# A change to a kernel

A Trainium2 kernel in Tile. Each change is traced through the code before it is run; then its result is given, and at the end why.

## The inputs

From the reference program:

~~~python
D_MODEL = 1024
BATCH = 1
SEQ = 512
DEPTH = 2
N_RET_HEADS = 4
RET_HEAD_DIM = 128
RET_WIDTH = N_RET_HEADS * RET_HEAD_DIM
POOL_WINDOWS = (2, 4, 8, 16)
POOL_GROUP_DIM = 128
POOL_WIDTH = len(POOL_WINDOWS) * POOL_GROUP_DIM
MIX_WIDTH = RET_WIDTH + POOL_WIDTH
IN_WIDTH = 4 * RET_WIDTH + POOL_WIDTH
CHUNK = 128
ROPE_BASE = 10000.0
CONV_WIDTH = 31
D_FF = -(-8 * D_MODEL // (3 * 256)) * 256
EPS = 1e-6
N_EVEN = (DEPTH + 1) // 2
N_ODD = DEPTH // 2
kernel_name = "retention_pool_conformer_hybrid"
_drawn_inputs = setup_inputs
def setup_inputs(seed: int = 0) -> dict:
    key = jax.random.key(seed)
    ks = jax.random.split(key, 24)
    f32 = jnp.float32
    def dense(k, shape, fan_in):
        return jax.random.normal(k, shape, f32) * (fan_in ** -0.5)
    def gain(k, shape):
        return 1.0 + 0.05 * jax.random.normal(k, shape, f32)
    def bias(k, shape):
        return 0.01 * jax.random.normal(k, shape, f32)
    return {
        "x": jax.random.normal(ks[0], (BATCH, SEQ, D_MODEL), f32),
        "positions": jnp.broadcast_to(jnp.arange(SEQ, dtype=jnp.int32), (BATCH, SEQ)),
        "mixer_norm_g": gain(ks[1], (DEPTH, D_MODEL)),
        "ffn_norm_g": gain(ks[2], (DEPTH, D_MODEL)),
        "final_norm_g": gain(ks[3], (D_MODEL,)),
        "ret_w_in": dense(ks[4], (N_EVEN, D_MODEL, IN_WIDTH), D_MODEL),
        "ret_norm_g": gain(ks[5], (N_EVEN, RET_WIDTH)),
        "pool_w": dense(ks[6], (N_EVEN, len(POOL_WINDOWS), POOL_GROUP_DIM, POOL_GROUP_DIM), POOL_GROUP_DIM),
        "pool_scale": gain(ks[7], (N_EVEN, POOL_WIDTH)),
        "mix_w_out": dense(ks[8], (N_EVEN, MIX_WIDTH, D_MODEL), MIX_WIDTH),
        "conv_w_pw1": dense(ks[9], (N_ODD, D_MODEL, 2 * D_MODEL), D_MODEL),
        "conv_b_pw1": bias(ks[10], (N_ODD, 2 * D_MODEL)),
        "conv_w_dw": dense(ks[11], (N_ODD, CONV_WIDTH, D_MODEL), CONV_WIDTH),
        "conv_b_dw": bias(ks[12], (N_ODD, D_MODEL)),
        "conv_ln_g": gain(ks[13], (N_ODD, D_MODEL)),
        "conv_ln_b": bias(ks[14], (N_ODD, D_MODEL)),
        "conv_w_pw2": dense(ks[15], (N_ODD, D_MODEL, D_MODEL), D_MODEL),
        "conv_b_pw2": bias(ks[16], (N_ODD, D_MODEL)),
        "ffn_w_gate": dense(ks[17], (DEPTH, D_MODEL, D_FF), D_MODEL),
        "ffn_w_up": dense(ks[18], (DEPTH, D_MODEL, D_FF), D_MODEL),
        "ffn_w_down": dense(ks[19], (DEPTH, D_FF, D_MODEL), D_FF),
    }
def setup_inputs(seed=0):
    import zlib
    import numpy as np
    out = dict(_drawn_inputs(seed))
    spreads = {}
    factors = {'ret_norm_g': 2.747,
     'conv_b_pw1': 8.0,
     'conv_b_dw': 6.593,
     'conv_ln_b': 22.095,
     'conv_b_pw2': 8.0,
     'pool_scale': 2.719,
     'conv_ln_g': 3.551}
    for name, (base, spread) in spreads.items():
        noise = np.random.default_rng([zlib.crc32(name.encode()), seed]).standard_normal(out[name].shape)
        drawn = base * np.exp(spread * noise) if base else spread * noise
        out[name] = __import__('jax').numpy.asarray(drawn.astype(out[name].dtype))
    for name, factor in factors.items():
        out[name] = (out[name] * factor).astype(out[name].dtype)
    return out
~~~

## The kernel

This version passes the check below. Parts that the changes do not touch are left out, as marked.

~~~python
from contextlib import ExitStack
import numpy as np
import concourse.bass as bass
import concourse.tile as tile
from concourse import mybir
from concourse._compat import with_exitstack
F32 = mybir.dt.float32
F32R = mybir.dt.float32r
I32 = mybir.dt.int32
AF = mybir.ActivationFunctionType
ALU = mybir.AluOpType
PSUM = bass.MemoryType.PSUM
P = 128
D = 1024
S = 512
KT = D // P
NT = S // P
H = 4
DFF = 2816
FT = DFF // P
FH = FT // 2
CW = 31
EPS = 1e-6
CHUNK = 2048
AHEAD = 1
WARM = 10
FULL = slice(0, S)
NDVE = 2
HALVES = (slice(0, S // 2), slice(S // 2, S))
_VEC = {}
# ... lines 31 to 35 left out
NVEC = _at
_CON = {}
# ... lines 38 to 41 left out
NCON = _at
TWO_PI = 6.283185307179586476925286766559
S1 = 2048.0
MAGIC = 12582912.0
# ... lines 46 to 51 left out
    for _ in range(n):
# ... lines 53 to 65 left out
def trunk(ctx: ExitStack, tc: tile.TileContext, a: dict):
    nc = tc.nc
    const = ctx.enter_context(tc.tile_pool(name="const", bufs=1))
    res = ctx.enter_context(tc.tile_pool(name="res", bufs=1))
    wp = ctx.enter_context(tc.tile_pool(name="wp", bufs=AHEAD + 1))
    xp = ctx.enter_context(tc.tile_pool(name="xp", bufs=1))
    wk = ctx.enter_context(tc.tile_pool(name="wk", bufs=2))
    sm = ctx.enter_context(tc.tile_pool(name="sm", bufs=2))
    pmm = ctx.enter_context(tc.tile_pool(name="pmm", bufs=3, space=PSUM))
    paux = ctx.enter_context(tc.tile_pool(name="paux", bufs=2, space=PSUM))
    vec = const.tile([P, NVEC], F32, name="vec")
    con = const.tile([P, NCON], F32, name="con")
    vg = const.tile([P, KT], F32, name="vg")
    def V(name, i=0, n=1):
        o, _ = _VEC[name]
        return vec[:, o + i:o + i + n]
    def C(name, i=0, n=None):
        o, w = _CON[name]
        return con[:, o + i:o + i + (w if n is None else n)]
    warm = sm.tile([P, 1], F32, tag="warm", name="warm", bufs=1)
# ... lines 86 to 89 left out
    ones = C("ones")
    zero = wk.tile([P, S], mybir.dt.bfloat16, tag="act", name="zero")
    nc.vector.memset(zero, 0.0)
    idle = paux.tile([P, S], F32, tag="aux", name="ps_idle")
    for _ in range(WARM):
# ... lines 95 to 103 left out
        for half in range(2):
# ... lines 105 to 109 left out
    def start_load():
        i = state["started"]
        if i >= len(plan):
            return
        state["started"] += 1
        name, j, kt, c = plan[i]
        raw = wp.tile([P, CHUNK], F32, tag="wr", name=f"wr{i}", bufs=AHEAD + 1)
        if i == 0:
            for k in range(KT):
                s = slice(k * c, (k + 1) * c)
                nc.sync.dma_start(X[:, k, :], xT[k])
                nc.sync.dma_start(raw[:, s], a[name][j][:, s])
            nc.sync.dma_start(con, a["con"])
        else:
            pieces = 4 if i == 1 else 1
            step = kt * c // pieces
            for k in range(pieces):
                s = slice(k * step, (k + 1) * step)
                nc.sync.dma_start(raw[:, s], a[name][j][:, s])
        raws[i] = raw
    def split_load(pieces=1):
        i = state["next"]
        if i >= len(plan):
            return
        if i not in raws:
            start_load()
        state["next"] += 1
        name, j, kt, c = plan[i]
        n = kt * c
        raw = raws.pop(i)
        wh = wp.tile([P, CHUNK], F32R, tag="wh", name=f"wh{i}")
        wl = wp.tile([P, CHUNK], F32R, tag="wl", name=f"wl{i}")
        ready[(name, j)] = (wh[:, :n].rearrange("p (k c) -> p k c", c=c),
                            wl[:, :n].rearrange("p (k c) -> p k c", c=c))
        pieces = KT if i == 0 else 4 if i == 1 else pieces
        step = n // pieces
        for k in range(pieces):
            s = slice(k * step, (k + 1) * step)
            nc.scalar.copy(wh[:, s], raw[:, s])
            nc.vector.tensor_tensor(wl[:, s], raw[:, s], wh[:, s].bitcast(F32), ALU.subtract)
            if i == 0:
                norm_input(k, vg[:, k:k + 1], None, xin)
            yield
    def chunk(name, j, ahead=AHEAD):
        i = state["used"]
        assert plan[i][:2] == (name, j), (plan[i], name, j)
        state["used"] += 1
        while state["next"] <= min(i + ahead, len(plan) - 1):
            for _ in split_load():
                pass
        return ready.pop((name, j))
    def mm3(out, wh, wl, xh, xl, start, stop):
        nc.tensor.matmul(out, lhsT=wh, rhs=xh, start=start, stop=False)
        nc.tensor.matmul(out, lhsT=wh, rhs=xl, start=False, stop=False)
        nc.tensor.matmul(out, lhsT=wl, rhs=xh, start=False, stop=stop)
    def feature_major(ps, wh, wl, xh, xl, cols=FULL, between={}):
        for k in range(KT):
            if k in between:
                between[k]()
            for i in range(2):
                c = slice(i * P, (i + 1) * P)
                mm3(ps[:, i, cols], wh[:, k, c], wl[:, k, c], xh[k][:, cols], xl[k][:, cols], k == 0, k == KT - 1)
    def split_scaled(h, l, src, scale):
        nc.scalar.activation(h, src, AF.Identity, scale=scale)
        nc.vector.scalar_tensor_tensor(l, src, scale, h.bitcast(F32), ALU.mult, ALU.subtract)
    def split(h, l, src):
        nc.scalar.copy(h, src)
        nc.vector.tensor_tensor(l, src, h.bitcast(F32), ALU.subtract)
    X = res.tile([P, KT, S], F32, name="X")
    xT = a["xT"].rearrange("(k p) s -> k p s", p=P)
    xin = None
    xgh = [None] * KT
    xgl = [None] * KT
    def norm_input(k, gain, acc, pool=None):
        pool = pool or xp
        xgh[k] = pool.tile([P, S], F32R, tag=f"xgh{k}", name=f"xgh{k}")
        xgl[k] = pool.tile([P, S], F32R, tag=f"xgl{k}", name=f"xgl{k}")
        split_scaled(xgh[k], xgl[k], X[:, k, :], gain)
        if acc is not None:
            square(k, acc)
    def square(k, acc):
        if k == 0:
            nc.scalar.activation(acc, X[:, 0, :], AF.Square)
        else:
            sq = wk.tile([P, S], F32, tag="sq", name=f"sq{k}")
            nc.scalar.activation(sq, X[:, k, :], AF.Square)
            nc.vector.tensor_tensor(acc, acc, sq, ALU.add)
    def rsqrt(v, n, tag):
        y = sm.tile([P, n], F32, tag=f"rs_y{tag}", name="rs_y")
        t = sm.tile([P, n], F32, tag=f"rs_t{tag}", name="rs_t")
        hv = sm.tile([P, n], F32, tag=f"rs_h{tag}", name="rs_h")
        half = sm.tile([P, n], I32, tag=f"rs_i{tag}", name="rs_i")
        nc.vector.tensor_single_scalar(half, v.bitcast(I32), 1, ALU.logical_shift_right)
        nc.vector.tensor_scalar(y.bitcast(I32), half, -1.0, float(0x5F3759DF), ALU.mult, ALU.add)
        nc.vector.tensor_scalar_mul(hv, v, -0.5)
        for _ in range(3):
            nc.vector.tensor_tensor(t, y, y, ALU.mult)
            nc.vector.tensor_tensor(t, t, hv, ALU.mult)
            nc.vector.scalar_tensor_tensor(y, t, 1.5, y, ALU.add, ALU.mult)
        return y
    def token_sums(acc, cols=FULL):
        ps = paux.tile([P, S], F32, tag="aux", name="ps_ms")
        n = (cols.stop - cols.start) // P
        for t in range(n):
            at = cols.start + t * P
            nc.tensor.matmul(ps[:, t:t + 1], lhsT=acc[:, at:at + P], rhs=ones, start=True, stop=True)
        return ps[:, :n]
    def spread(v, name, out=None):
        n = v.shape[1]
        ps = paux.tile([P, S], F32, tag="aux", name=f"ps_{name}")
        for t in range(n):
            nc.tensor.matmul(ps[:, t * P:(t + 1) * P], lhsT=v[:, t:t + 1].to_broadcast([P, P]),
                             rhs=ident, start=True, stop=True)
        if out is None:
            out = wk.tile([P, n * P], F32, tag=f"bc_{name}", name=f"bc_{name}", bufs=1)
        nc.scalar.copy(out, ps[:, :n * P])
        return out
    def inv_rms(acc, cols=FULL, out=None):
        ps = token_sums(acc, cols)
        n = ps.shape[1]
        v = sm.tile([P, n], F32, tag=f"ms{n}", name="ms")
        nc.vector.tensor_scalar(v, ps, 1.0 / D, EPS, ALU.mult, ALU.add)
        r = rsqrt(v, n, f"a{n}")
        return r, spread(r, "rms", out)
    def new_acc():
        return wk.tile([P, S], F32, tag="acc", name="acc", bufs=1)
    def pair(name):
        return pmm.tile([P, 2, S], F32, tag="mm", name=name)
    def add_residual(j, ps, gain=None, acc=None, bias=None):
        xx = X[:, 2 * j:2 * j + 2, :]
        if bias is None:
            nc.vector.tensor_tensor(xx, ps, xx, ALU.add)
        else:
            for i in range(2):
                nc.vector.scalar_tensor_tensor(X[:, 2 * j + i, :], ps[:, i, :], bias(2 * j + i),
                                               X[:, 2 * j + i, :], ALU.add, ALU.add)
        if acc is not None:
            for i in range(2):
# ... lines 248 to 250 left out
                else:
                    square(k, acc)
    def both(ap):
        return ap.unsqueeze(1).to_broadcast([P, 2, S])
    def mixer():
        nonlocal xin
        with ExitStack() as m:
            mx = m.enter_context(tc.tile_pool(name="mx", bufs=1, reuse_waits="tile"))
            xin = mx
            acc = new_acc()
            wh0, wl0 = chunk("w_qk", 0)
            HP, HS = P // 2, S // 2
            posi = mx.tile([P, HS], I32, tag="u", name="posi")
            for i in range(2):
                nc.sync.dma_start(posi[i * HP:(i + 1) * HP], a["pos"][i * HS:(i + 1) * HS].partition_broadcast(HP))
            nc.sync.dma_start(vec, a["vec"])
            qk = [xp.tile([P, S], F32, tag=f"xgh{i}", name=f"qk{i}") for i in range(8)]
            pss = [pair("ps_qk0")]
            feature_major(pss[0], wh0, wl0, xgh, xgl)
            for k in range(KT):
                square(k, acc)
            rtok, rb = inv_rms(acc)
            ang = mx.tile([P, HS], F32, tag="win", name="ang", bufs=2)
            kq = mx.tile([P, HS], F32, tag="win", name="kq", bufs=2)
            cosr = mx.tile([P, S], F32, name="cosr")
            sinr = mx.tile([P, S], F32, name="sinr")
            nc.vector.tensor_copy(ang, posi)
            nc.vector.tensor_scalar_mul(ang, ang, C("invf"))
            for scale, bits, n in ((S1, 5, 10), (1.0, 12, 4)):
                nc.vector.tensor_scalar(kq, ang, 1.0 / (TWO_PI * scale), MAGIC, ALU.mult, ALU.add)
                nc.vector.tensor_scalar_sub(kq, kq, MAGIC)
                for c in _parts(bits, n):
                    nc.vector.scalar_tensor_tensor(ang, kq, -c * scale, ang, ALU.mult, ALU.add)
            nc.vector.tensor_scalar(ang, ang, 3.1415925, -3.1415925, ALU.min, ALU.max)
            nc.scalar.activation(kq, ang, AF.Abs)
            nc.vector.tensor_scalar(kq, kq, -1.0, TWO_PI / 4, ALU.mult, ALU.add)
            for src in range(2):
                ps_, ts_ = slice(src * HP, (src + 1) * HP), slice(src * HS, (src + 1) * HS)
                for dst in range(2):
                    pd = slice(dst * HP, (dst + 1) * HP)
                    nc.scalar.activation(cosr[pd, ts_], kq[ps_], AF.Sin)
                    nc.scalar.activation(sinr[pd, ts_], ang[ps_], AF.Sin, scale=1.0 - 2.0 * dst)
            nc.vector.tensor_tensor(cosr, cosr, rb, ALU.mult)
            nc.vector.tensor_tensor(sinr, sinr, rb, ALU.mult)
            for j in range(4):
                if j:
                    pss.append(pair(f"ps_qk{j}"))
                    feature_major(pss[j], *chunk("w_qk", j), xgh, xgl)
                for i in range(2):
                    q = qk[2 * j + i]
                    b = wk.tile([P, S], F32, tag="act", name="rot")
                    nc.vector.tensor_tensor(q, pss[j][:, i, :], cosr, ALU.mult)
                    nc.vector.tensor_tensor(b[:HP], pss[j][HP:, i, :], sinr[HP:], ALU.mult)
                    nc.vector.tensor_tensor(b[HP:], pss[j][:HP, i, :], sinr[:HP], ALU.mult)
                    nc.vector.tensor_tensor(q, q, b, ALU.add)
            dec = mx.tile([P, H, S], F32, name="dec")
            nc.sync.dma_start(dec, a["dec"].rearrange("h p s -> p h s"))
            pw = wk.tile([P, 4, P], F32, tag="gu", name="pw")
            pwh = mx.tile([P, 4, P], F32R, name="pwh")
            pwl = mx.tile([P, 4, P], F32R, name="pwl")
            nc.sync.dma_start(pw, a["pool_w"].rearrange("g c d -> c g d"))
            split(pwh, pwl, pw)
            mh = [None] * KT
            ml = [None] * KT
            for g in range(4):
                mh[4 + g] = mx.tile([P, S], F32R, name=f"mh{4 + g}")
                ml[4 + g] = mx.tile([P, S], F32R, name=f"ml{4 + g}")
            def pool_group(gi, ps):
                w = (2, 4, 8, 16)[gi]
                u = mx.tile([P, 16 + S], F32, tag="u", name="u")
# ... lines 321 to 323 left out
                while d < w:
                    nxt = mx.tile([P, 16 + S], F32, tag="win", name="win", bufs=2)
# ... lines 326 to 328 left out
                y = wk.tile([P, S], F32, tag="act", name="y")
# ... lines 330 to 332 left out
                yh = mx.tile([P, S], F32R, tag="yh", name="yh")
                yl = mx.tile([P, S], F32R, tag="yl", name="yl")
                split(yh, yl, y)
                po = paux.tile([P, S], F32, tag="aux", name=f"ps_p{gi}")
# ... lines 337 to 361 left out
            v = [xp.tile([P, S], F32, tag=f"xgl{t}", name=f"v{t}") for t in range(NT)]
            token_major("v", lambda t, ps: nc.vector.tensor_scalar_mul(v[t], ps, rtok[:, t:t + 1]))
            pos_ = [pair(f"ps_o{i}") for i in range(2)]
            for h in range(H):
                sT = []
                for j in range(NT):
                    n = S - j * P
                    ps = paux.tile([P, S], F32, tag="aux", name=f"ps_s{h}{j}")
                    nc.tensor.matmul(ps[:, :n], lhsT=qk[4 + h][:, j * P:(j + 1) * P], rhs=qk[h][:, j * P:],
                                     start=True, stop=True)
                    s = mx.tile([P, n], F32, tag=f"sT{j}", name=f"sT{h}{j}", bufs=2)
# ... lines 373 to 379 left out
            ret = [xp.tile([P, S], F32, tag=f"xgl{t}", name=f"ret{t}") for t in range(NT)]
            st = sm.tile([P, NT * H, 6], F32, name="st", bufs=1)
            ag = sm.tile([P, NT * H, 2], F32, name="ag", bufs=1)
# ... lines 383 to 391 left out
            var = sm.tile([P, NT * H], F32, name="var", bufs=1)
# ... lines 393 to 398 left out
            def gate(t, ps):
                sg = xp.tile([P, S], F32, tag=f"xgl{4 + t}", name=f"sg{t}")
                nc.scalar.activation(sg, ps, AF.Silu, scale=rtok[:, t:t + 1])
                nc.vector.tensor_tensor(ret[t], ret[t], sg, ALU.mult)
            token_major("g", gate)
            acc = new_acc()
            for j2 in range(2):
                ws = [chunk("w_o", 2 * j2 + jj) for jj in range(2)]
                pss = [pair(f"ps_wo{2 * j2 + jj}") for jj in range(2)]
                for ks in ((4, 5, 6, 7), (0, 1, 2, 3)):
                    for jj in range(2):
                        wh, wl = ws[jj]
                        for k in ks:
                            if mh[k] is None:
                                pt = paux.tile([P, S], F32, tag="aux", name=f"ps_t{k}")
                                for t in range(NT):
                                    nc.tensor.transpose(pt[:, t * P:(t + 1) * P], ret[t][:, k * P:(k + 1) * P], ident)
                                mh[k] = mx.tile([P, S], F32R, tag=f"xgh{k}", name=f"mh{k}")
                                ml[k] = mx.tile([P, S], F32R, tag=f"xgl{k}", name=f"ml{k}")
                                split_scaled(mh[k], ml[k], pt, V("ret_g", k))
                            for i in range(2):
                                mm3(pss[jj][:, i, :], wh[:, k, i * P:(i + 1) * P], wl[:, k, i * P:(i + 1) * P],
                                    mh[k], ml[k], k == 4, k == 3)
                for jj in range(2):
                    add_residual(2 * j2 + jj, pss[jj], lambda k: V("ffn_g", k), acc)
            return acc
    def ffn(layer, acc, gain):
        with tc.tile_pool(name=f"hp{layer}", bufs=FH + 2, reuse_waits="tile") as hp:
            return ffn_in(layer, acc, gain, hp)
    def ffn_in(layer, acc, gain, hp):
        nacc = rb = None
        for half in range(2):
            hh, hl = [], []
            for f in range(FH):
                wh, wl = chunk(f"w_gu{layer}", half * FH + f)
                ps = pair(f"ps_gu{f}")
                feature_major(ps, wh, wl, xgh, xgl)
                if rb is None:
                    _, rb = inv_rms(acc)
                t = wk.tile([P, 2, S], F32, tag="gu", name="gu")
                s = wk.tile([P, S], F32, tag="act", name="act")
                nc.vector.tensor_tensor(t, ps, both(rb), ALU.mult)
                nc.scalar.activation(s, t[:, 0, :], AF.Silu)
                nc.vector.tensor_tensor(s, s, t[:, 1, :], ALU.mult)
                hh.append(hp.tile([P, S], F32R, tag="hh", name=f"hh{f}"))
                hl.append(hp.tile([P, S], F32R, tag="hl", name=f"hl{f}"))
                split(hh[f], hl[f], s)
            if half:
                nacc = new_acc()
            for j in range(3 if gain is None and half else 4):
                ps = pair(f"ps_dn{j}")
                for i in range(2):
                    down(ps, i, *chunk(f"w_dn{layer}", half * 8 + 2 * j + i), hh, hl)
                add_residual(j, ps, gain, nacc)
        if gain is None:
            finish(hh, hl, nacc)
        return nacc
    def down(ps, i, wh, wl, hh, hl, cols=FULL, between={}):
        for f in range(FH):
            if f in between:
                between[f]()
            mm3(ps[:, i, cols], wh[:, f, :], wl[:, f, :], hh[f][:, cols], hl[f][:, cols], f == 0, f == FH - 1)
    def finish(hh, hl, acc):
        A, B = HALVES
        for k in range(6):
            nc.scalar.activation(X[:, k, :], X[:, k, :], AF.Identity, scale=V("fin_g", k))
        ps = pair("ps_dn3")
        pts, stats = {}, {}
        def tail_add(i, cols):
            x = X[:, 6 + i, cols]
            nc.vector.tensor_tensor(x, ps[:, i, cols], x, ALU.add)
            sq = wk.tile([P, S // 2], F32, tag="sq", name="sqf")
            nc.scalar.activation(sq, x, AF.Square)
            nc.vector.tensor_scalar_mul(x, x, V("fin_g", 6 + i))
            return sq
        def turn(t, ks):
            if t not in pts:
                pts[t] = pair(f"ps_x{t}")
            for k in ks:
                nc.tensor.transpose(pts[t][:, k // 4, k % 4 * P:(k % 4 + 1) * P], X[:, k, t * P:(t + 1) * P], ident)
        def sums(cols, sqs):
            ps_ = stats[cols.start] = paux.tile([P, S], F32, tag="aux", name="ps_fs")
            for t in range(2):
                for n, src in enumerate([acc[:, cols]] + sqs):
                    nc.tensor.matmul(ps_[:, t:t + 1], lhsT=src[:, t * P:(t + 1) * P], rhs=ones,
                                     start=n == 0, stop=n == len(sqs))
        def scale_rows(cols):
            v = sm.tile([P, 2], F32, tag="ms2", name="ms")
            nc.vector.tensor_scalar(v, stats[cols.start][:, :2], 1.0 / D, EPS, ALU.mult, ALU.add)
            r = rsqrt(v, 2, "a2")
            for t in range(2):
                at = cols.start // P + t
                o = [wk.tile([P, S], F32, tag=g, name="o") for g in ("gu", "act")]
                nc.scalar.mul(o[0], pts[at][:, 0, :], r[:, t:t + 1])
                nc.vector.tensor_scalar_mul(o[1], pts[at][:, 1, :], r[:, t:t + 1])
                for i, q in enumerate((nc.scalar, nc.sync)):
                    q.dma_start(a["out"][at * P:(at + 1) * P, i * S:(i + 1) * S], o[i])
        w6 = chunk("w_dn1", 14)
        w7 = chunk("w_dn1", 15)
# ... lines 498 to 501 left out
        def at3():
            sums(A, [s6, s7])
            turn(0, range(8))
        def at6():
            turn(1, range(8))
# ... lines 507 to 515 left out
    def conv(acc):
        with ExitStack() as m:
            cx = m.enter_context(tc.tile_pool(name="cx", bufs=1, reuse_waits="tile"))
            cw = m.enter_context(tc.tile_pool(name="cw", bufs=2, reuse_waits="tile"))
            W = CW + S
            HS = S // 2
            rb = None
            d = cx.tile([P, KT, S], F32, name="d")
            zl = cx.tile([P, KT, S], F32R, name="zl")
            zh = cx.tile([P, KT, S], F32R, name="zh")
            dsum = new_acc()
            mus = cx.tile([P, S], F32, name="mus")
            lrs = cx.tile([P, S], F32, name="lrs")
            us, Rs, dgs = {}, {}, {}
            def gated(j, ps, cols):
                n = cols.stop - cols.start
                if j not in us:
                    us[j] = cw.tile([P, W], F32, tag="uv" if j < NDVE else "u", name=f"u{j}")
                    nc.vector.memset(us[j][:, :CW], 0.0)
                t = wk.tile([P, 2, n], F32, tag="gu", name="gu")
                s = wk.tile([P, n], F32, tag="act", name="act")
                nc.vector.tensor_tensor(t, ps[:, :, cols], rb[:, cols].unsqueeze(1).to_broadcast([P, 2, n]), ALU.mult)
                nc.scalar.activation(s, t[:, 1, :], AF.Sigmoid, bias=V("b_pw1", 8 + j))
                nc.vector.scalar_tensor_tensor(us[j][:, CW + cols.start:CW + cols.stop], t[:, 0, :], V("b_pw1", j), s,
                                               ALU.add, ALU.mult)
                if j < NDVE:
                    return
                if j not in Rs:
                    Rs[j] = cw.tile([P, 4, 28 + S], F32, tag="R", name=f"R{j}")
                    dgs[j] = cw.tile([P, 4, 8, 32], F32, tag="dg", name=f"dg{j}")
                    nc.gpsimd.tensor_tensor(
                        dgs[j].rearrange("p i g c -> p (i g) c"),
                        V("dw", 32 * j, 32).unsqueeze(2).to_broadcast([P, 32, 32]),
                        C("mask32").unsqueeze(1).to_broadcast([P, 32, 32]), ALU.mult)
                lo, hi = cols.start + 28 if cols.start else 0, cols.stop + 28
                for q in range(4):
                    nc.sync.dma_start(Rs[j][32 * q:32 * q + 32, :, lo:hi],
                                      us[j][:, q + lo:q + hi])
            def conv_tile(j, cols, between={}):
                if j < NDVE:
                    o = d[:, j, cols]
                    for q in range(CW):
                        at = slice(1 + q + cols.start, 1 + q + cols.stop)
                        if q == 0:
                            nc.vector.tensor_scalar(o, us[j][:, at], V("dwc", CW * j), V("b_dw", j), ALU.mult, ALU.add)
                        else:
                            nc.vector.scalar_tensor_tensor(o, us[j][:, at], V("dwc", CW * j + q), o, ALU.mult, ALU.add)
                else:
                    ps = paux.tile([P, S], F32, tag="aux", name=f"ps_c{j}")
                    n = cols.stop - cols.start
                    for g in range(8):
                        if g in between:
                            between[g]()
                        for i in range(4):
                            nc.tensor.matmul(ps[32 * i:32 * i + 32, :n], lhsT=dgs[j][:, i, g, :],
                                             rhs=Rs[j][:, i, 4 * g + cols.start:4 * g + cols.stop],
                                             start=g == 0, stop=g == 7, skip_group_check=True)
                    return ps[:, :n]
            def product(j, ps, w, cols, between={}):
                nonlocal rb
                feature_major(ps, *w, xgh, xgl, cols, between)
                if rb is None:
                    _, rb = inv_rms(acc)
            NP = KT - 3
            s1 = dsum
            s2 = cx.tile([P, S], F32, name="s2")
            piv = mus
            def bias_tile(j, ps):
                nc.scalar.activation(d[:, j, :], ps, AF.Identity, bias=V("b_dw", j))
            def first_sums(j):
                if j == 0:
                    nc.vector.tensor_copy(dsum, d[:, 0, :])
                else:
                    nc.vector.tensor_tensor(dsum, dsum, d[:, j, :], ALU.add)
            def second_sums(j, cols):
                sq = s2 if j == 0 else wk.tile([P, cols.stop - cols.start], F32, tag="sq", name="sqc")
                nc.scalar.activation(sq, d[:, j, cols], AF.Square)
                if j:
                    nc.vector.tensor_tensor(s2[:, cols], s2[:, cols], sq, ALU.add)
            def pivot_tile(j, ps, cols):
                dj = d[:, j, cols]
                nc.vector.scalar_tensor_tensor(dj, ps, V("b_dw", j), piv[:, cols], ALU.add, ALU.subtract)
                nc.vector.tensor_tensor(s1[:, cols], s1[:, cols], dj, ALU.add)
                second_sums(j, cols)
            def two(ap):
                return ap.unsqueeze(1).to_broadcast([P, 2, HS])
            def stats(cols):
                p1, p2 = token_sums(s1, cols), token_sums(s2, cols)
                mean = sm.tile([P, 2], F32, tag="lm", name="mean", bufs=1)
                var = sm.tile([P, 2], F32, tag="lv", name="var", bufs=1)
                t = sm.tile([P, 2], F32, tag="lt", name="msq", bufs=1)
                nc.vector.tensor_scalar_mul(mean, p1, 1.0 / D)
                nc.vector.tensor_scalar(var, p2, 1.0 / D, EPS, ALU.mult, ALU.add)
                nc.vector.tensor_tensor(t, mean, mean, ALU.mult)
                nc.vector.tensor_tensor(var, var, t, ALU.subtract)
                return mean, rsqrt(var, 2, "a2")
            def centre(cols):
                for j in range(0, KT, 2):
                    dj = d[:, j:j + 2, cols]
                    nc.vector.tensor_tensor(dj, dj, two(mus[:, cols]), ALU.subtract)
            def swish(cols, between={}):
                for j in range(0, KT, 2):
                    if j in between:
                        between[j]()
                    dj = d[:, j:j + 2, cols]
                    nc.vector.tensor_tensor(dj, dj, two(lrs[:, cols]), ALU.mult)
                    for i in (j, j + 1):
                        nc.scalar.activation(d[:, i, cols], d[:, i, cols], AF.Silu, scale=V("ln_g", i), bias=V("ln_b", i))
                    if j:
                        split_z(j - 2, cols)
                split_z(KT - 2, cols)
            def split_z(j, cols):
                dj = d[:, j:j + 2, cols]
                nc.vector.tensor_copy(zh[:, j:j + 2, cols], dj)
                nc.vector.tensor_tensor(zl[:, j:j + 2, cols], dj, zh[:, j:j + 2, cols].bitcast(F32), ALU.subtract)
            for j in range(KT - 2):
                ps = pair(f"ps_pw{j}")
                product(j, ps, chunk("w_pw1", j), FULL)
                gated(j, ps, FULL)
                if j > NDVE:
                    bias_tile(j - 1, conv_tile(j - 1, FULL))
            for j in range(NDVE):
                conv_tile(j, FULL)
            for j in range(NP):
                first_sums(j)
            A, B = HALVES
            zhs = [zh[:, k, :] for k in range(KT)]
            zls = [zl[:, k, :] for k in range(KT)]
            row = {}
            def pivot():
                v = sm.tile([P, NT], F32, tag="lp", name="piv", bufs=1)
                nc.vector.tensor_scalar_mul(v, token_sums(dsum), 1.0 / (NP * P))
                row["piv"] = v
            def note(name, f, *args):
                row[name] = f(*args)
            with tc.manual_schedule(engines={mybir.EngineType.PE, mybir.EngineType.DVE, mybir.EngineType.Activation,
                                             mybir.EngineType.SP}):
                p6, p7 = [pair(f"ps_pw{j}") for j in (6, 7)]
                w6 = chunk("w_pw1", 6)
                start_load()
                product(6, p6, w6, A, {4: pivot, 7: lambda: spread(row["piv"], "mu", piv)})
                gated(6, p6, A)
                nc.vector.scalar_tensor_tensor(s1, piv, -float(NP), dsum, ALU.mult, ALU.add)
                for j in range(NP):
                    nc.vector.tensor_tensor(d[:, j, :], d[:, j, :], piv, ALU.subtract)
                    second_sums(j, FULL)
                c5 = conv_tile(5, FULL)
                w7 = chunk("w_pw1", 7, 0)
                product(7, p7, w7, A)
                start_load()
                pivot_tile(5, c5, FULL)
                gated(7, p7, A)
                product(6, p6, w6, B)
                c6 = conv_tile(6, A)
                gated(6, p6, B)
                for _ in split_load():
                    pass
                pivot_tile(6, c6, A)
                product(7, p7, w7, B)
                gated(7, p7, B)
                warm = sm.tile([P, 1], F32, tag="warm", name="warm2", bufs=1)
                nc.scalar.activation(warm, ones, AF.Silu)
                load = split_load(2)
                next(load)
                pivot_tile(7, conv_tile(7, A), A)
                c6 = conv_tile(6, B, {4: lambda: note("A", stats, A)})
                pivot_tile(6, c6, B)
                c7 = conv_tile(7, B, {0: lambda: spread(row["A"][0], "mu", mus[:, A]),
                                      2: lambda: spread(row["A"][1], "lrs", lrs[:, A])})
                centre(A)
                swish(A, {4: lambda: pivot_tile(7, c7, B)})
                w0 = chunk("w_pw2", 0, 0)
                w1 = chunk("w_pw2", 1, 0)
                q0, q1 = [pair(f"ps_p2{j}") for j in range(2)]
                feature_major(q0, *w0, zhs, zls, A, {4: lambda: note("B", stats, B),
                                                     7: lambda: spread(row["B"][0], "mu", mus[:, B])})
                next(load)
                centre(B)
                feature_major(q1, *w1, zhs, zls, A, {3: lambda: spread(row["B"][1], "lrs", lrs[:, B])})
                swish(B)
                feature_major(q0, *w0, zhs, zls, B)
                feature_major(q1, *w1, zhs, zls, B)
            nacc = new_acc()
            for j in range(4):
                ps = (q0, q1)[j] if j < 2 else pair(f"ps_p2{j}")
                if j >= 2:
                    feature_major(ps, *chunk("w_pw2", j), zhs, zls)
                add_residual(j, ps, lambda k: V("ffn_g", 8 + k), nacc, bias=lambda k: V("b_pw2", k))
            return nacc
    acc = mixer()
    acc = ffn(0, acc, lambda k: V("mix_g", 8 + k))
    acc = conv(acc)
    acc = ffn(1, acc, None)
def _chunks(w, cols, kt=None):
    K, M = w.shape
    kt = K // P if kt is None else kt
    n = K // (kt * P)
    a = w.reshape(n, kt, P, M // cols, cols).transpose(0, 3, 2, 1, 4)
    return np.ascontiguousarray(a).reshape(n * (M // cols), P, kt * cols)
def _paired(a, b):
    K, M = a.shape
    return np.stack([a.reshape(K, M // P, P), b.reshape(K, M // P, P)], 2).reshape(K, 2 * M)
def _cols(v):
    return np.asarray(v).reshape(-1, P).T
def _constants():
# ... lines 721 to 726 left out
    half = P // 2
    inv = f(10000.0) ** (-np.arange(half, dtype=f) / f(half))
    con[:, _CON["invf"][0]] = np.tile(inv.astype(f), 2)
# ... lines 730 to 737 left out
def kernel(**inputs):
# ... lines 739 to 767 left out
    for name, v in ins.items():
        v = np.ascontiguousarray(v)
        arrays[f"in_{name}"] = v
        args[name] = nc.dram_tensor(f"in_{name}", v.shape, mybir.dt.from_np(v.dtype), kind="ExternalInput").ap()
    args["out"] = nc.dram_tensor("out_0", (S, D), F32, kind="ExternalOutput").ap()
# ... lines 773 to 777 left out
~~~

## The check

Each version is built for the chip and then run in the instruction-level simulator with its race detector on. The run must end, and the outputs must be finite and agree with the reference within bounds. A version can fail by a data race, a semaphore race, a deadlock, NaN or inf, wrong values, a read of memory that it has not written, or a refusal by the build. The simulator fills memory that was never written with NaN and refuses most reads of bytes that still belong to an earlier tile. Tile gives a tile its slot at its first write; tiles of one tag take their slots in the order in which the code first writes them, while other ready work may be reordered; a deadlock over slots is found when the kernel is built.

## Change 1, to the kernel above

~~~diff
--- before.py
+++ after.py
@@ -162,8 +162,8 @@
         nc.tensor.matmul(out, lhsT=wh, rhs=xh, start=start, stop=False)
         nc.tensor.matmul(out, lhsT=wh, rhs=xl, start=False, stop=False)
         nc.tensor.matmul(out, lhsT=wl, rhs=xh, start=False, stop=stop)
-    def feature_major(ps, wh, wl, xh, xl, cols=FULL, between={}):
-        for k in range(KT):
+    def feature_major(ps, wh, wl, xh, xl, cols=FULL, between={}, ks=range(KT)):
+        for k in ks:
             if k in between:
                 between[k]()
             for i in range(2):
@@ -224,13 +224,10 @@
             out = wk.tile([P, n * P], F32, tag=f"bc_{name}", name=f"bc_{name}", bufs=1)
         nc.scalar.copy(out, ps[:, :n * P])
         return out
-    def inv_rms(acc, cols=FULL, out=None):
-        ps = token_sums(acc, cols)
-        n = ps.shape[1]
-        v = sm.tile([P, n], F32, tag=f"ms{n}", name="ms")
-        nc.vector.tensor_scalar(v, ps, 1.0 / D, EPS, ALU.mult, ALU.add)
-        r = rsqrt(v, n, f"a{n}")
-        return r, spread(r, "rms", out)
+    def inv_rms(acc):
+        v = sm.tile([P, NT], F32, tag="ms", name="ms")
+        nc.vector.tensor_scalar(v, token_sums(acc), 1.0 / D, EPS, ALU.mult, ALU.add)
+        return rsqrt(v, NT, "a4")
     def new_acc():
         return wk.tile([P, S], F32, tag="acc", name="acc", bufs=1)
     def pair(name):
@@ -269,7 +266,12 @@
             feature_major(pss[0], wh0, wl0, xgh, xgl)
             for k in range(KT):
                 square(k, acc)
-            rtok, rb = inv_rms(acc)
+            rtok = inv_rms(acc)
+            pss.append(pair("ps_qk1"))
+            row = {}
+            feature_major(pss[1], *chunk("w_qk", 1), xgh, xgl,
+                          between={5: lambda: row.update(rb=spread(rtok, "rms"))})
+            rb = row["rb"]
             ang = mx.tile([P, HS], F32, tag="win", name="ang", bufs=2)
             kq = mx.tile([P, HS], F32, tag="win", name="kq", bufs=2)
             cosr = mx.tile([P, S], F32, name="cosr")
@@ -289,19 +291,20 @@
                 for dst in range(2):
                     pd = slice(dst * HP, (dst + 1) * HP)
                     nc.scalar.activation(cosr[pd, ts_], kq[ps_], AF.Sin)
-                    nc.scalar.activation(sinr[pd, ts_], ang[ps_], AF.Sin, scale=1.0 - 2.0 * dst)
+                    nc.scalar.activation(sinr[pd, ts_], ang[ps_], AF.Sin, scale=2.0 * dst - 1.0)
             nc.vector.tensor_tensor(cosr, cosr, rb, ALU.mult)
             nc.vector.tensor_tensor(sinr, sinr, rb, ALU.mult)
             for j in range(4):
-                if j:
+                if j > 1:
                     pss.append(pair(f"ps_qk{j}"))
                     feature_major(pss[j], *chunk("w_qk", j), xgh, xgl)
                 for i in range(2):
                     q = qk[2 * j + i]
                     b = wk.tile([P, S], F32, tag="act", name="rot")
+                    nc.scalar.copy(b[:HP], pss[j][HP:, i, :])
+                    nc.scalar.copy(b[HP:], pss[j][:HP, i, :])
                     nc.vector.tensor_tensor(q, pss[j][:, i, :], cosr, ALU.mult)
-                    nc.vector.tensor_tensor(b[:HP], pss[j][HP:, i, :], sinr[HP:], ALU.mult)
-                    nc.vector.tensor_tensor(b[HP:], pss[j][:HP, i, :], sinr[:HP], ALU.mult)
+                    nc.vector.tensor_tensor(b, b, sinr, ALU.mult)
                     nc.vector.tensor_tensor(q, q, b, ALU.add)
             dec = mx.tile([P, H, S], F32, name="dec")
             nc.sync.dma_start(dec, a["dec"].rearrange("h p s -> p h s"))
@@ -426,23 +429,30 @@
         with tc.tile_pool(name=f"hp{layer}", bufs=FH + 2, reuse_waits="tile") as hp:
             return ffn_in(layer, acc, gain, hp)
     def ffn_in(layer, acc, gain, hp):
-        nacc = rb = None
+        nacc = None
+        row = {}
         for half in range(2):
             hh, hl = [], []
+            def hidden(ps):
+                t = wk.tile([P, 2, S], F32, tag="gu", name="gu")
+                s = wk.tile([P, S], F32, tag="act", name="act")
+                nc.vector.tensor_tensor(t, ps, both(row["rb"]), ALU.mult)
+                nc.scalar.activation(s, t[:, 0, :], AF.Silu)
+                nc.vector.tensor_tensor(s, s, t[:, 1, :], ALU.mult)
+                hh.append(hp.tile([P, S], F32R, tag="hh", name=f"hh{len(hh)}"))
+                hl.append(hp.tile([P, S], F32R, tag="hl", name=f"hl{len(hl)}"))
+                split(hh[-1], hl[-1], s)
+            pss = []
             for f in range(FH):
                 wh, wl = chunk(f"w_gu{layer}", half * FH + f)
-                ps = pair(f"ps_gu{f}")
-                feature_major(ps, wh, wl, xgh, xgl)
-                if rb is None:
-                    _, rb = inv_rms(acc)
-                t = wk.tile([P, 2, S], F32, tag="gu", name="gu")
-                s = wk.tile([P, S], F32, tag="act", name="act")
-                nc.vector.tensor_tensor(t, ps, both(rb), ALU.mult)
-                nc.scalar.activation(s, t[:, 0, :], AF.Silu)
-                nc.vector.tensor_tensor(s, s, t[:, 1, :], ALU.mult)
-                hh.append(hp.tile([P, S], F32R, tag="hh", name=f"hh{f}"))
-                hl.append(hp.tile([P, S], F32R, tag="hl", name=f"hl{f}"))
-                split(hh[f], hl[f], s)
+                pss.append(pair(f"ps_gu{f}"))
+                late = {}
+                if not half and f == 1:
+                    r = inv_rms(acc)
+                    late = {5: lambda: row.update(rb=spread(r, "rms"))}
+                feature_major(pss[-1], wh, wl, xgh, xgl, between=late)
+                while pss and row:
+                    hidden(pss.pop(0))
             if half:
                 nacc = new_acc()
             for j in range(3 if gain is None and half else 4):
@@ -519,7 +529,6 @@
             cw = m.enter_context(tc.tile_pool(name="cw", bufs=2, reuse_waits="tile"))
             W = CW + S
             HS = S // 2
-            rb = None
             d = cx.tile([P, KT, S], F32, name="d")
             zl = cx.tile([P, KT, S], F32R, name="zl")
             zh = cx.tile([P, KT, S], F32R, name="zh")
@@ -527,7 +536,7 @@
             mus = cx.tile([P, S], F32, name="mus")
             lrs = cx.tile([P, S], F32, name="lrs")
             us, Rs, dgs = {}, {}, {}
-            def gated(j, ps, cols):
+            def gated(j, ps, cols, between=lambda: None):
                 n = cols.stop - cols.start
                 if j not in us:
                     us[j] = cw.tile([P, W], F32, tag="uv" if j < NDVE else "u", name=f"u{j}")
@@ -536,6 +545,7 @@
                 s = wk.tile([P, n], F32, tag="act", name="act")
                 nc.vector.tensor_tensor(t, ps[:, :, cols], rb[:, cols].unsqueeze(1).to_broadcast([P, 2, n]), ALU.mult)
                 nc.scalar.activation(s, t[:, 1, :], AF.Sigmoid, bias=V("b_pw1", 8 + j))
+                between()
                 nc.vector.scalar_tensor_tensor(us[j][:, CW + cols.start:CW + cols.stop], t[:, 0, :], V("b_pw1", j), s,
                                                ALU.add, ALU.mult)
                 if j < NDVE:
@@ -571,26 +581,16 @@
                                              rhs=Rs[j][:, i, 4 * g + cols.start:4 * g + cols.stop],
                                              start=g == 0, stop=g == 7, skip_group_check=True)
                     return ps[:, :n]
-            def product(j, ps, w, cols, between={}):
-                nonlocal rb
-                feature_major(ps, *w, xgh, xgl, cols, between)
-                if rb is None:
-                    _, rb = inv_rms(acc)
-            NP = KT - 3
+            PV = (NDVE, NDVE + 1)
             s1 = dsum
             s2 = cx.tile([P, S], F32, name="s2")
             piv = mus
             def bias_tile(j, ps):
                 nc.scalar.activation(d[:, j, :], ps, AF.Identity, bias=V("b_dw", j))
-            def first_sums(j):
-                if j == 0:
-                    nc.vector.tensor_copy(dsum, d[:, 0, :])
-                else:
-                    nc.vector.tensor_tensor(dsum, dsum, d[:, j, :], ALU.add)
             def second_sums(j, cols):
-                sq = s2 if j == 0 else wk.tile([P, cols.stop - cols.start], F32, tag="sq", name="sqc")
+                sq = s2 if j == PV[0] else wk.tile([P, cols.stop - cols.start], F32, tag="sq", name="sqc")
                 nc.scalar.activation(sq, d[:, j, cols], AF.Square)
-                if j:
+                if j != PV[0]:
                     nc.vector.tensor_tensor(s2[:, cols], s2[:, cols], sq, ALU.add)
             def pivot_tile(j, ps, cols):
                 dj = d[:, j, cols]
@@ -609,43 +609,61 @@
                 nc.vector.tensor_tensor(t, mean, mean, ALU.mult)
                 nc.vector.tensor_tensor(var, var, t, ALU.subtract)
                 return mean, rsqrt(var, 2, "a2")
-            def centre(cols):
-                for j in range(0, KT, 2):
-                    dj = d[:, j:j + 2, cols]
-                    nc.vector.tensor_tensor(dj, dj, two(mus[:, cols]), ALU.subtract)
-            def swish(cols, between={}):
-                for j in range(0, KT, 2):
-                    if j in between:
-                        between[j]()
-                    dj = d[:, j:j + 2, cols]
-                    nc.vector.tensor_tensor(dj, dj, two(lrs[:, cols]), ALU.mult)
-                    for i in (j, j + 1):
-                        nc.scalar.activation(d[:, i, cols], d[:, i, cols], AF.Silu, scale=V("ln_g", i), bias=V("ln_b", i))
-                    if j:
-                        split_z(j - 2, cols)
-                split_z(KT - 2, cols)
+            def centre(j, cols):
+                dj = d[:, j:j + 2, cols]
+                nc.vector.tensor_tensor(dj, dj, two(mus[:, cols]), ALU.subtract)
+            def swish(j, cols):
+                dj = d[:, j:j + 2, cols]
+                nc.vector.tensor_tensor(dj, dj, two(lrs[:, cols]), ALU.mult)
+                for i in (j, j + 1):
+                    nc.scalar.activation(d[:, i, cols], d[:, i, cols], AF.Silu, scale=V("ln_g", i), bias=V("ln_b", i))
             def split_z(j, cols):
                 dj = d[:, j:j + 2, cols]
                 nc.vector.tensor_copy(zh[:, j:j + 2, cols], dj)
                 nc.vector.tensor_tensor(zl[:, j:j + 2, cols], dj, zh[:, j:j + 2, cols].bitcast(F32), ALU.subtract)
+            row = {}
+            def pivot():
+                nc.vector.tensor_tensor(dsum, d[:, PV[0], :], d[:, PV[1], :], ALU.add)
+                v = sm.tile([P, NT], F32, tag="lp", name="piv", bufs=1)
+                nc.vector.tensor_scalar_mul(v, token_sums(dsum), 1.0 / (2 * P))
+                row["piv"] = v
+            def into_sums(j):
+                dj = d[:, j, :]
+                nc.vector.tensor_tensor(dj, dj, piv, ALU.subtract)
+                if j not in PV:
+                    nc.vector.tensor_tensor(s1, s1, dj, ALU.add)
+                second_sums(j, FULL)
+            pss = []
             for j in range(KT - 2):
-                ps = pair(f"ps_pw{j}")
-                product(j, ps, chunk("w_pw1", j), FULL)
-                gated(j, ps, FULL)
+                late = {}
+                if j == 1:
+                    r = inv_rms(acc)
+                    late = {5: lambda: row.update(rb=spread(r, "rms"))}
+                if j == PV[1] + 2:
+                    late = {6: pivot}
+                pss.append(pair(f"ps_pw{j}"))
+                feature_major(pss[j], *chunk("w_pw1", j), xgh, xgl, between=late)
+                if j:
+                    rb = row["rb"]
+                    for i in (0, 1) if j == 1 else (j,):
+                        gated(i, pss[i], FULL)
+                if j == PV[1] + 2:
+                    spread(row["piv"], "mu", piv)
+                    nc.vector.scalar_tensor_tensor(s1, piv, -2.0, dsum, ALU.mult, ALU.add)
+                    for i in PV:
+                        into_sums(i)
                 if j > NDVE:
-                    bias_tile(j - 1, conv_tile(j - 1, FULL))
+                    ps = conv_tile(j - 1, FULL)
+                    if j - 1 in PV:
+                        bias_tile(j - 1, ps)
+                    else:
+                        pivot_tile(j - 1, ps, FULL)
             for j in range(NDVE):
                 conv_tile(j, FULL)
-            for j in range(NP):
-                first_sums(j)
+                into_sums(j)
             A, B = HALVES
             zhs = [zh[:, k, :] for k in range(KT)]
             zls = [zl[:, k, :] for k in range(KT)]
-            row = {}
-            def pivot():
-                v = sm.tile([P, NT], F32, tag="lp", name="piv", bufs=1)
-                nc.vector.tensor_scalar_mul(v, token_sums(dsum), 1.0 / (NP * P))
-                row["piv"] = v
             def note(name, f, *args):
                 row[name] = f(*args)
             with tc.manual_schedule(engines={mybir.EngineType.PE, mybir.EngineType.DVE, mybir.EngineType.Activation,
@@ -653,46 +671,57 @@
                 p6, p7 = [pair(f"ps_pw{j}") for j in (6, 7)]
                 w6 = chunk("w_pw1", 6)
                 start_load()
-                product(6, p6, w6, A, {4: pivot, 7: lambda: spread(row["piv"], "mu", piv)})
+                feature_major(p6, *w6, xgh, xgl, A)
                 gated(6, p6, A)
-                nc.vector.scalar_tensor_tensor(s1, piv, -float(NP), dsum, ALU.mult, ALU.add)
-                for j in range(NP):
-                    nc.vector.tensor_tensor(d[:, j, :], d[:, j, :], piv, ALU.subtract)
-                    second_sums(j, FULL)
                 c5 = conv_tile(5, FULL)
                 w7 = chunk("w_pw1", 7, 0)
-                product(7, p7, w7, A)
+                feature_major(p7, *w7, xgh, xgl, A)
                 start_load()
                 pivot_tile(5, c5, FULL)
                 gated(7, p7, A)
-                product(6, p6, w6, B)
+                feature_major(p6, *w6, xgh, xgl, B)
                 c6 = conv_tile(6, A)
                 gated(6, p6, B)
                 for _ in split_load():
                     pass
                 pivot_tile(6, c6, A)
-                product(7, p7, w7, B)
-                gated(7, p7, B)
-                warm = sm.tile([P, 1], F32, tag="warm", name="warm2", bufs=1)
-                nc.scalar.activation(warm, ones, AF.Silu)
+                pivot_tile(7, conv_tile(7, A), A)
+                feature_major(p7, *w7, xgh, xgl, B, {4: lambda: note("A", stats, A),
+                                                     7: lambda: spread(row["A"][0], "mu", mus[:, A])})
+                centre(0, A)
+                gated(7, p7, B, lambda: centre(2, A))
+                c6 = conv_tile(6, B, {2: lambda: spread(row["A"][1], "lrs", lrs[:, A])})
                 load = split_load(2)
-                next(load)
-                pivot_tile(7, conv_tile(7, A), A)
-                c6 = conv_tile(6, B, {4: lambda: note("A", stats, A)})
+                swish(0, A)
+                centre(4, A)
+                swish(2, A)
+                split_z(0, A)
+                centre(6, A)
+                swish(4, A)
+                split_z(2, A)
                 pivot_tile(6, c6, B)
-                c7 = conv_tile(7, B, {0: lambda: spread(row["A"][0], "mu", mus[:, A]),
-                                      2: lambda: spread(row["A"][1], "lrs", lrs[:, A])})
-                centre(A)
-                swish(A, {4: lambda: pivot_tile(7, c7, B)})
+                swish(6, A)
+                split_z(4, A)
                 w0 = chunk("w_pw2", 0, 0)
                 w1 = chunk("w_pw2", 1, 0)
                 q0, q1 = [pair(f"ps_p2{j}") for j in range(2)]
-                feature_major(q0, *w0, zhs, zls, A, {4: lambda: note("B", stats, B),
-                                                     7: lambda: spread(row["B"][0], "mu", mus[:, B])})
+                feature_major(q0, *w0, zhs, zls, A, ks=range(2))
+                pivot_tile(7, conv_tile(7, B), B)
+                split_z(6, A)
                 next(load)
-                centre(B)
-                feature_major(q1, *w1, zhs, zls, A, {3: lambda: spread(row["B"][1], "lrs", lrs[:, B])})
-                swish(B)
+                feature_major(q0, *w0, zhs, zls, A, {5: lambda: note("B", stats, B)}, ks=range(2, KT))
+                next(load)
+                feature_major(q1, *w1, zhs, zls, A, {0: lambda: spread(row["B"][0], "mu", mus[:, B]),
+                                                     5: lambda: spread(row["B"][1], "lrs", lrs[:, B])})
+                centre(0, B)
+                centre(2, B)
+                for j in range(0, KT, 2):
+                    swish(j, B)
+                    if j < 4:
+                        centre(j + 4, B)
+                    if j:
+                        split_z(j - 2, B)
+                split_z(6, B)
                 feature_major(q0, *w0, zhs, zls, B)
                 feature_major(q1, *w1, zhs, zls, B)
             nacc = new_acc()
~~~

### Trace

1. Diff hunks, in order.
 - `feature_major` gains `ks=range(KT)`.
 - `inv_rms` returns only the `[P, NT]` row, with tags `ms` and `rs_*a4`; `spread` moves to the callers.
 - Mixer: `ps_qk1` is computed before the rope, with `spread` at its k=5.
 - Rope: the sign of `sinr` flips; two ScalarE copies fill `b`, then one full multiply.
 - `ffn_in`: `hidden` is deferred until `row` holds `rb`.
 - Conv: `rb` comes from `row`; `gated` gains `between`; `product`, `first_sums` and `NP` go; `PV = (2, 3)`; `centre` and `swish` work per pair.
 - Conv loop: the pivot moves to j=5.
 - Manual block: reordered; `warm2` is gone; both `next(load)` calls now come after `w0` and `w1`.

2. `ks`. For `q0` the calls use `ks=range(2)` and then `range(2, KT)`. The flags `k == 0` and `k == KT - 1` give one start at k=0 and one stop at k=7. `conv_tile(7, B)` runs in between, into a `paux` bank, while `q0` lies in `pmm`. Its `start` clears only its own bank, which agrees with the zero region that the Trainium skill gives in "PSUM — Partial Sum Buffer". The accumulation is intact.

3. Mixer. `row["rb"]` is written at k=5 of `ps_qk1` and read after that call. `j > 1` avoids repeating j=1, and chunks are used in the order 0, 1, 2, 3. `pss[0]` and `pss[1]` are held together, and `pmm` has three slots. Every chunk-2 load follows the matmuls of chunk 0 in the code.

4. Rope sign. Old: `sinr[:HP]` = +sin and `sinr[HP:]` = -sin, with `b[:HP] = ps[HP:] * sinr[HP:]` = -ps[HP:]·sin. New: dst=0 has scale -1, so `sinr[:HP]` = -sin, and `b[:HP]` = ps[HP:] times that. The lower half gives +ps[:HP]·sin both times. The values are equal. ScalarE may read PSUM and write SBUF, and the starts 0 and 64 are quadrant starts.

5. FFN. At half 0, f=0, `row` is empty, so `pss` keeps `ps_gu0`. At f=1, `inv_rms` is issued, `spread` runs at k=5, and then `hidden` drains both pairs. From f=2 on each pair drains at once; in half 1 `row` is already full. `hh` and `hl` are filled in f order. Two held pairs fit in three slots.

6. Conv loop. j=0 has no `gated`. j=1 sets `rb` and gates 0 and 1. j=3 and j=4 write d[2] and d[3] by `bias_tile`. At j=5, k=6, `pivot` reads both. `s1` = d2 + d3 - 2·piv; `into_sums(2)` writes all of `s2` before `into_sums(3)` adds to it. `conv_tile(4)` then goes through `pivot_tile`, and tiles 0 and 1 through `into_sums`. Is a tile missing or counted twice? 2, 3, 4, 0, 1 are each counted once, leaving 5, 6 and 7 to the manual block. `dsum` shares the single `acc` slot; the old `acc` is last read at j=1, before `pivot` writes.

7. `mus` doubles as `piv`. Does the mean of half A overwrite a pivot still needed? `mus[:, A]` is written at k=7 of `p7` half B, after `pivot_tile(7, ..., A)`; the pivots of 6 and 7 for B read only columns B. The B mean comes after `pivot_tile(7, ..., B)`. This closes.

8. `aux` slots (two) in the manual block: c5, c6A, c7A, two sums, a spread, c6B, spread lrs, c7B, two sums, two spreads. Each new tile's predecessor two back has its reader earlier in the order: for c7A it is `pivot_tile(5)`, for the A sums they are `pivot_tile(6)` and `pivot_tile(7)`. No block here.

9. Weight chunks in the manual block; call the plan index of `w_pw1` 6 "n". `chunk("w_pw1", 5)` left `state["next"]` = n+1. `w6 = chunk("w_pw1", 6)` with ahead 1 loads n+1, so next = n+2. `w7 = chunk("w_pw1", 7, 0)` loads nothing. `for _ in split_load(): pass` loads n+2 (`w_pw2` 0), so next = n+3. Its `wh` takes the slot of w6, whose last matmuls, `feature_major(p6, *w6, ..., B)`, are already issued.

10. `load = split_load(2)`: the body contains `yield`, so this is a generator and nothing runs, not even `i = state["next"]`. In the old code `next(load)` followed at once, bound i = n+3 and raised next to n+4. In the new code the first `next(load)` comes after `w1`. What does `w1 = chunk("w_pw2", 1, 0)` then find? Its i is n+3 and next is n+3, so `while state["next"] <= min(i + ahead, ...)` holds and a separate `split_load()` loads n+3 completely. Next becomes n+4. `w0` needed no load.

11. The slots are now: `wp` has `bufs=AHEAD + 1` = 2 and `wh` is one tag. n+2 (`w0`) holds one slot and n+3 (`w1`) the other, having taken that of w7.

12. The first `next(load)` now binds i = n+4, the chunk after `w_pw2` 1 (later code asks for `w_pw2` 2 next). It calls `start_load()` if no raw exists, then writes `nc.scalar.copy(wh[:, s], raw[:, s])` into a third `wh` tile. That first write needs the slot of `w0` to be released.

13. When is `w0` released? Its last reader is `feature_major(q0, *w0, zhs, zls, B)`, near the end of the block. That call reads `zh` columns B, written by `split_z(j, B)`, which reads the output of the ScalarE Silu in `swish(j, B)`. Those Silus stand after `next(load)` in the code.

14. Could ScalarE run the Silus first? `tc.manual_schedule(engines={PE, DVE, Activation, SP})` names Activation, so the written order holds there. The Trainium skill, under "PSUM — Partial Sum Buffer", also states that the ScalarE queue is strict FIFO. The slot of `w1` offers no way out: its last reader is `feature_major(q1, *w1, ..., B)`, later still. The cycle is: copy of n+4 → release of `w0` → `q0` half B on TensorE → `split_z` B → Silu B on ScalarE → behind the copy.

15. DVE is caught too: the `wl` subtraction of n+4 stands before `centre(0, B)` and waits for the same copy, and for a `wl` slot held the same way.

16. Forecast. Arithmetic, PSUM groups, pivots and the deferred FFN work trace clean. The moved `next(load)` turns the second half of the `w_pw2` 1 load into a load of the following chunk, with both `wh` slots held by tiles whose last readers depend on later ScalarE work. It is independent of timing and of the hidden lines, since the chunk counters are fixed by printed code. A deadlock over slots, found at build, is expected first.

Verdict before the run: it deadlocks (chance of passing: 4 in 100).

### Result

The version deadlocked.

~~~text
DeadlockException: Deadlock detected!
Tile wh62_4796 (needed by I-4798, InstTensorCopy from kernel.py::148) is waiting for a slot of tag 'wh' of pool 'wp' (bufs=2); all of that tag's slots are held by wh60_4535, wh61_4736.
Tile wr64_5147 (needed by I-5148, InstDMACopy from kernel.py::128) is waiting for a slot of tag 'wr' of pool 'wp' (bufs=2); all of that tag's slots are held by wr62_4794, wr63_5076.
If the tiles on a line above must be live at the same time, raise bufs= for their tag or give some of them another tag.
  line 802, in kernel: with tile.TileContext(nc) as tc:
~~~

## Trying a fix

Steps 10 to 13 found it: wh60 is w0, wh61 is w1, and wh62 is the first next(load), bound after the w1 chunk call. wr64 waits behind wr62, which that copy leaves unread. The generator must bind 61, so the w1 chunk call belongs after the first next(load) call; the patch puts it after both.

~~~diff
--- before.py
+++ after.py
@@ -704,5 +704,4 @@
                 split_z(4, A)
                 w0 = chunk("w_pw2", 0, 0)
-                w1 = chunk("w_pw2", 1, 0)
                 q0, q1 = [pair(f"ps_p2{j}") for j in range(2)]
                 feature_major(q0, *w0, zhs, zls, A, ks=range(2))
@@ -712,4 +711,5 @@
                 feature_major(q0, *w0, zhs, zls, A, {5: lambda: note("B", stats, B)}, ks=range(2, KT))
                 next(load)
+                w1 = chunk("w_pw2", 1, 0)
                 feature_major(q1, *w1, zhs, zls, A, {0: lambda: spread(row["B"][0], "mu", mus[:, B]),
                                                      5: lambda: spread(row["B"][1], "lrs", lrs[:, B])})
~~~

The first next(load) now binds 61 and reuses the slot of w7, whose last matmuls come earlier; the second writes its other half. The chunk call then finds 61 ready and loads nothing. Chunk 62 is split only after both B products. The remaining risk is a fault in the reordered sums or the second FFN that the deadlock hid, though counts of aux and mm slots recount clean. Chance of passing: 90 in 100.

The patched version passed the check.

The run confirms that one moved line clears the deadlock and that no second fault stood behind it; the patched version was not run on a chip. The patch cures the fault and adds no order beyond need: both `next(load)` calls stay where the change put them and now split `w_pw2` 1 in two pieces. It gives up only the early place of the `w1` call, and no other printed place has the slip.

## Why change 1 failed

The rule is that a generator runs no line before its first `next`, so it binds its chunk index there and not at `load = split_load(2)`; a `chunk` call in between that has something to load moves the shared counter. It comes from the `yield` in `split_load` and the counters in the code. Before the change, `next(load)` stood directly after the creation, so `chunk` found `w_pw2` 1 in `ready` and loaded nothing.

On a chip. The build stops while the instructions are being ordered, so no program exists and nothing reaches a chip.

The trace in hindsight. The forecast was right, by the real cause. Steps 10 to 14 decided it: generator unstarted, counter unmoved, third `wh` tile, last reader behind the copy.

Step 16 is false in "turns the second half of the `w_pw2` 1 load into a load of the following chunk". Both pieces move to the following chunk: the first `next(load)` binds it and the second would continue it, while `w_pw2` 1 is loaded whole by `chunk`.

The counters of step 9 hold on a recount. Step 15's DVE block is not named by the message. The pass of the patched version supports the closures in steps 2 to 8.

To carry over. When a change moves the first `next()` of a load generator past another consumer of the same counter, rerun the counter by hand. Then check whether the tile it now writes needs a slot whose last reader stands later in a manually scheduled order.
